# A change to a kernel

A Trainium2 kernel in raw Bass. Each change is traced through the code before it is run; then its result is given, and at the end why.

## The inputs

From the reference program:

~~~python
D_MODEL = 1024
BATCH = 1
SEQ = 256
DEPTH = 2
POOL_WINDOWS = (2, 4, 8, 16)
POOL_GROUP = 128
POOL_WIDTH = POOL_GROUP * len(POOL_WINDOWS)
ATTN_HEADS = 8
HEAD_DIM = 64
ATTN_WIDTH = ATTN_HEADS * HEAD_DIM
MOBA_BLOCK = 256
MOBA_TOPK = 3
Q_CHUNK = 64
RNN_BLOCKS = 10
RNN_BLOCK = 128
RNN_WIDTH = RNN_BLOCKS * RNN_BLOCK
RNN_CONV = 4
RG_C = 8.0
D_FF = 2816
FFN_CONV = 3
EPS = 1e-6
NEG_INF = -1e30
N_EVEN = (DEPTH + 1) // 2
N_ODD = DEPTH // 2
DEPTH_2 = 1
N_BRANCH = 4
D_MIX = D_MODEL // N_BRANCH
HEAD_A = 64
H_A = D_MIX // HEAD_A
LORA_W = 32
LORA_A = 32
LORA_V = 32
LORA_G = 64
LNX_EPS = 64e-5
CHUNK = 128
GROUP_B = 64
G_B = D_MIX // GROUP_B
CONV_K = 3
GROUP_D = 16
G_D = D_MIX // GROUP_D
N_STATE = 64
D_FF_2 = 4 * D_MODEL
LN_EPS = 1e-5
A_COLS = 3 * D_MIX + LORA_W + LORA_A + LORA_G
B_COLS = 2 * D_MIX
C_COLS = 3 * D_MIX
D_COLS = D_MIX
GATE_COLS = N_BRANCH * D_MODEL
OFF_B = A_COLS
OFF_C = OFF_B + B_COLS
OFF_D = OFF_C + C_COLS
OFF_G = OFF_D + D_COLS
def setup_inputs(seed=0):
    out = dict(first_inputs(seed))
    for name, value in second_inputs(seed + 1).items():
        if name != "x":
            out[name + "_2"] = value
    return out
def setup_inputs(seed=0):
    import zlib
    import numpy as np
    out = dict(_drawn_inputs(seed))
    spreads = {}
    factors = {'pa_q_gain': 5.107,
     'pa_k_gain': 5.546,
     'rg_conv_b': 2.992,
     'rg_b_a': 64.0,
     'rg_b_x': 47.717,
     'ffn_conv_b': 5.204,
     'rwkv_w2_2': 8.0,
     'rwkv_a0_2': 8.0,
     'rwkv_a2_2': 4.32,
     'rwkv_kk_2': 26.56,
     'rwkv_ka_2': 6.289,
     'rwkv_rk_2': 3.112,
     'rwkv_lnx_w_2': 8.0,
     'rwkv_lnx_b_2': 64.0,
     'sg_ln_w_2': 8.0,
     'sg_ln_b_2': 64.0,
     'sg_bs_2': 7.443,
     's5_a_re_2': 64.0,
     's5_a_im_2': 64.0,
     's5_b_re_2': 64.0,
     's5_b_im_2': 64.0,
     's5_c_re_2': 64.0,
     's5_c_im_2': 64.0,
     's5_log_dt_2': 64.0}
    for name, (base, spread) in spreads.items():
        noise = np.random.default_rng([zlib.crc32(name.encode()), seed]).standard_normal(out[name].shape)
        drawn = base * np.exp(spread * noise) if base else spread * noise
        out[name] = __import__('jax').numpy.asarray(drawn.astype(out[name].dtype))
    for name, factor in factors.items():
        out[name] = (out[name] * factor).astype(out[name].dtype)
    return out
~~~

## The kernel

This version passes the check below. Parts that the changes do not touch are left out, as marked.

~~~python
from contextlib import ExitStack
import concourse.bass as bass
import numpy as np
from concourse import mybir
F32 = mybir.dt.float32
F32R = mybir.dt.float32r
ALU = mybir.AluOpType
ACT = mybir.ActivationFunctionType
AX = mybir.AxisListType.X
MUL, ADD, SUB, MAX, MIN = ALU.mult, ALU.add, ALU.subtract, ALU.max, ALU.min
T = 256
TWO_PI = 6.283185307179586
# ... lines 13 to 150 left out
    def up(self, key, by=1):
        self.n += by
        self.at[key] = self.n
        return self.sem, by
    def alias(self, key):
        self.at[key] = self.n
    def wait_ge(self, e, key=None):
        if not Signal.dry:
            v, k = self.n if key is None else self.at[key], (id(e), id(self))
            if Signal.passed.get(k, 0) < v:
                Signal.passed[k] = v
                e.wait_ge(self.sem, v)
class Blank:
    def then_inc(self, *_):
        return self
# ... lines 166 to 169 left out
def build(nc, d, out):
    with ExitStack() as ctx:
        cnt = [0]
        def alloc(stack, name, shape, dt=F32):
            cnt[0] += 1
            return stack.enter_context(nc.sbuf_tensor(f"{name}_{cnt[0]}", shape, dt))
        def signal(name):
            return Signal(ctx.enter_context(nc.semaphore("s_" + name)))
        ps = [ctx.enter_context(nc.psum_tensor(f"ps{i}", [128, 512], F32)) for i in range(8)]
        cst = alloc(ctx, "cst", [128, NCONST])
        vec = alloc(ctx, "vec", [128, NVEC])
        x = alloc(ctx, "x", [128, 8, T])
        hh = alloc(ctx, "hh", [128, 8, T + 128], F32R)
        hl = alloc(ctx, "hl", [128, 8, T + 128], F32R)
        rw4 = alloc(ctx, "raw", [128, 4, T])
        raw = [rw4[:, i, :] for i in range(4)]
        alloc(ctx, "fill", [128, 80])
        whi = [alloc(ctx, f"whi{i}", [128, 8, 128], F32R) for i in range(NS)]
        st = ExitStack()
        ring = [alloc(st, f"ring{i}", [128, 8, 128]) for i in range(NR)]
        st.close()
        wlo = [alloc(ctx, f"wlo{i}", [128, 8, 128], F32R) for i in range(NR)]
        rst = alloc(ctx, "rst", [128, T])
# ... lines 193 to 199 stand in the diff
        mod = alloc(ctx, "mod", [128, 48])
        gsc = alloc(ctx, "gsc", [128, 2, 8])
        cf = alloc(ctx, "cf", [128, 8, 10])
        sc32 = alloc(ctx, "sc32", [128, 8, 32])
        mrow = alloc(ctx, "mrow", [128, 512])
# ... lines 205 to 207 left out
        sq = alloc(st, "sq", [128, 4, T])
# ... lines 209 to 263 left out
        lo_ = alloc(st, "lo", [128, T])
        omu, mid, en = (alloc(st, n, [128, 8]) for n in ("omu", "mid", "en"))
        s2 = ExitStack()
# ... lines 267 to 273 stand in the diff
        cb, cc_ = (alloc(s2, "c" + n, [128, 2, T]) for n in "bc")
        gu = alloc(s2, "gu", [128, 2, T])
        gv = alloc(s2, "gv", [128, 2, T])
        me = alloc(s2, "me", [128, 2, T])
        ws = alloc(s2, "ws", [128, 4, 128])
        bs_ = alloc(s2, "bs", [128, 4, 128])
        gvT = alloc(s2, "gvT", [128, 2, 256])
        alloc(s2, "fill", [128, 88])
        mgh = alloc(s2, "mgh", [128, 8, T], F32R)
        mgl = alloc(s2, "mgl", [128, 8, T], F32R)
        bd = alloc(s2, "bd", [128, 2, 2, 64])
        cd = alloc(s2, "cd", [128, 2, 8, 16])
        cc = alloc(s2, "cc", [128, 2, 8, 16])
        s2.close()
# ... lines 288 to 298 left out
        fk, fr = kr[:, 0:2, :], kr[:, 2:4, :]
        Bs, Ks = bks[:, 0:2, :], bks[:, 2:4, :]
        fv, fe = ve[:, 0:2, :], ve[:, 2:4, :]
        aa, ld = al_[:, 0:2, :], al_[:, 2:4, :]
# ... lines 303 to 305 left out
        fg, yb, yc, yd = (yin[:, 2 * n:2 * n + 2, :] for n in range(4))
# ... lines 307 to 310 left out
        def C(name, lo=0, hi=None):
            n = dict(CONSTS)[name]
            return cst[:, COFF[name] + lo:COFF[name] + (n if hi is None else hi)]
        def P(name, i=0, n=1):
            return vec[:, VOFF[name] + i:VOFF[name] + i + n]
# ... lines 316 to 318 left out
        cpar = [s5p[:, n, :] for n in range(20)]
# ... lines 320 to 335 left out
        gslot, turns, before, held = {}, 0, {}, [None] * 3
# ... lines 337 to 347 left out
        wab_in, lora_in, s5_in, sg_in, x_out = (signal(n) for n in ("wab_in", "lora_in", "s5_in", "sg_in", "x_out"))
# ... lines 349 to 351 left out
        mean, root, scaled, hhigh, hlow = (signal(n) for n in ("mean", "root", "scaled", "hhigh", "hlow"))
# ... lines 353 to 355 left out
        at_pe, at_act, at_dve, at_pool = signal("attn_pe"), signal("attn_act"), signal("attn_dve"), signal("attn_pool")
# ... lines 357 to 360 left out
        sg_pe, sg_act, sg_dve = signal("sg_pe"), signal("sg_act"), signal("sg_dve")
        s5_pe, s5_act, s5_dve, s5_pool = signal("s5_pe"), signal("s5_act"), signal("s5_dve"), signal("s5_pool")
        rw_pe, rw_act, rw_dve = signal("rwkv_pe"), signal("rwkv_act"), signal("rwkv_dve")
        fin, landed_late = signal("final"), signal("landed_late")
        where = {}
# ... lines 366 to 378 left out
        def tensor_program(e):
# ... lines 380 to 395 left out
            def give(key, s, ev):
                b = where[key]
                held.discard(b)
                freed[b] = s, ev
# ... lines 400 to 414 left out
            def project(w, ms, n):
                linear(w, ms, lambda k: (hh[:, k, 0:T], hl[:, k, 0:T]), 8, lambda k: hlow.wait_ge(e, (n, "scaled", k)))
# ... lines 417 to 476 left out
            def pool_attn():
# ... lines 478 to 511 left out
                def spread(g):
                    p = take(("b", g))
                    at_act.wait_ge(e, ("ivk", g))
                    for j in range(2):
                        for z in range(2):
                            t = mm(p[:, j * T + z * 128:j * T + z * 128 + 128], ivk[:, z, j, :], ident)
                    t.then_inc(*at_pe.up(("b", g)))
                    give(("b", g), at_dve, ("k", 2 * g + 1))
# ... lines 520 to 527 left out
                def pool_out(g):
                    p = take(("po", g))
                    at_pool.wait_ge(e, ("pool", g))
                    poolw_in.wait_ge(e, "all")
                    mm(p[:, 0:T], pw[:, g, :], vf[:, g, :]).then_inc(*at_pe.up(("po", g)))
                    give(("po", g), at_dve, ("pal", g))
                def scores(hd):
                    j, r = hd // 2, 64 * (hd % 2)
                    p = take(("s", hd))
                    qh, kh = qk[r:r + 64, j, :], qk[r:r + 64, 4 + j, :]
# ... lines 538 to 540 left out
                    mm(p[:, 128:384], qh[:, 128:256], kh).then_inc(*at_pe.up(("s", hd)))
# ... lines 542 to 560 left out
                part = {"N": sums, "B": spread, "S": scores, "P": lambda hd: None, "T": turn_p, "V": values, "O": values_of, "G": pool_out, "A": mod_step}
# ... lines 562 to 592 left out
            def rglru():
                def ri(m):
                    p = take(("ri", m))
                    wab_in.wait_ge(e, "all")
# ... lines 597 to 636 left out
            def y_of(m, n):
# ... lines 638 to 640 left out
                {0: rw_dve, 1: sg_dve, 2: sv_dve, 3: s5_act}[n].wait_ge(e, "y")
# ... lines 642 to 646 left out
            def mixers():
                def column(m):
# ... lines 649 to 652 left out
                    if m < 7:
                        give(("w_in", m), rw_dve, ("scaled" if m in lifted else "shift", m))
                    elif m < 11:
                        give(("w_in", m), sg_act, ("in", m - 7))
# ... lines 657 to 660 left out
                    else:
                        give(("w_in", m), s5_act, ("u", m - 17))
# ... lines 663 to 668 left out
                def sg():
                    p = take("sg_mean")
                    for j in range(2):
                        sg_act.wait_ge(e, ("in", 2 + j))
                        t = mm(p[:, 0:T], ones, gv[:, j, :], j == 0, j == 1)
                    t.then_inc(*sg_pe.up("mean"))
# ... lines 675 to 685 stand in the diff
                    for z in range(2):
                        for j in range(2):
                            t = e.transpose(p[:, (2 * z + j) * 128:(2 * z + j + 1) * 128], gv[:, j, z * 128:z * 128 + 128], ident)
                    t.then_inc(*sg_pe.up("turn"))
                    give("sg_turn", sg_act, "turn")
                    yield
                    for j in range(2):
                        p = take(("sg_mix", j))
                        sg_act.wait_ge(e, "turn")
                        sg_dve.wait_ge(e, "ws")
                        for v in range(2):
                            g = 2 * j + v
                            for z in range(2):
                                t = mm(p[64 * v:64 * v + 64, z * 128:z * 128 + 128], gvT[:, z, g * 64:g * 64 + 64], ws[:, g, :])
                        t.then_inc(*sg_pe.up(("mix", j)))
                        give(("sg_mix", j), sg_dve, ("mix", j))
                    yield
                def s5():
                    yield
                    def out(i):
                        hf = i // 4
                        p = ps[where["s5y", hf]] if i % 4 else take(("s5y", hf))
                        s5_dve.wait_ge(e, ("z", i))
                        for c in range(2):
                            t = mm(p[:, 0:T], cp[:, c, i, :], z5[:, i % 2, c, :], i % 4 == 0 and c == 0, i % 4 == 3 and c == 1)
                        t.then_inc(*s5_pe.up(("y", i)))
                        if i % 4 == 3:
                            give(("s5y", hf), s5_dve, ("y", hf))
# ... lines 714 to 720 stand in the diff
                        t.then_inc(*s5_pe.up(("in", i)))
                        give(("s5", i), s5_dve, ("turned", i))
                        if i:
                            out(i - 1)
# ... lines 725 to 727 left out
                def rwkv():
                    yield
                    names = ("lw", "la", "lg")
                    lw, la, lg = (take(n) for n in names)
                    lora_in.wait_ge(e, "all")
                    rw_act.wait_ge(e, "lg_in")
                    for j in range(2):
                        c, o = slice(j * 128, j * 128 + 128), slice(j * T, j * T + T)
                        mm(lw[:, o], lora[0:32, c], lo_[0:32, :])
                        mm(la[:, o], lora[32:64, c], lo_[32:64, :])
                        t = mm(lg[:, o], lora[64:128, c], lo_[64:128, :])
                    t.then_inc(*rw_pe.up("lora"))
                    for n in names:
                        give(n, rw_act, n)
                    yield
# ... lines 743 to 749 stand in the diff
                    p = take("bn")
                    rw_dve.wait_ge(e, "rk")
                    mm(p[:, 0:512], blk, fe).then_inc(*rw_pe.up("bn"))
# ... lines 753 to 859 left out
                    mm(p[:, :], blk, fe).then_inc(*rw_pe.up("ln_var"))
# ... lines 861 to 901 left out
        def scalar_program(e):
            split = [0]
            ada = [0]
            def act(o, i, func, scale=1.0, bias=0.0, acc=None):
                return e.activation(o, i, func, bias=bias, scale=scale, accum_out=acc)
# ... lines 907 to 1007 left out
            def pool_attn():
# ... lines 1009 to 1031 left out
                def spread(g):
                    at_dve.wait_ge(e, ("iv", g))
                    if g:
                        at_pe.wait_ge(e, ("b", 0))
                    for z in range(2):
                        i = iv[:, g, z * 8:z * 8 + 8].rearrange("p (j s) -> p j s", j=2)[:, :, 2:4].unsqueeze(3).to_broadcast([128, 2, 2, 64])
                        t = act(ivk[:, z, :, :].rearrange("p j (s d) -> p j s d", s=2), i, ACT.Copy)
                    t.then_inc(*at_act.up(("ivk", g)))
# ... lines 1040 to 1058 left out
                part = {"N": sums, "B": spread, "S": scores, "P": lambda hd: None, "T": turn_p, "V": values, "O": values_of, "G": pool_out, "A": mod_step}
# ... lines 1060 to 1109 left out
            def rglru():
                stat.wait_ge(e, 2)
                e.dma_start(wab[:, :, :], d["rg_wab"]).then_inc(*wab_in.up("all", 16))
                h_tiles(2)
                def last_tap(m):
                    if m < 3:
                        rg_dve.wait_ge(e, ("lift", m))
                    act(xr[:, m, :], xl[:, m, :] if m < 3 else out_of("rg_w_in", m + 10), ACT.Identity, P("rg_cw", 30 + m), P("rg_cb", m)).then_inc(*rg_act.up(("x", m)))
# ... lines 1118 to 1132 left out
                def roots(g):
                    a_, b_ = FOURS[g]
                    rg_dve.wait_ge(e, ("size", g))
                    act(xr[:, a_:b_, :], xr[:, a_:b_, :], ACT.Sqrt).then_inc(*rg_act.up(("root", g)))
# ... lines 1137 to 1141 left out
                def high_of_y(m):
                    rg_dve.wait_ge(e, ("y", m))
                    act(yh[:, m:m + 2, :], gate[:, m:m + 2, :], ACT.Copy).then_inc(*rg_act.up(("yh", m)))
# ... lines 1145 to 1152 left out
                for m in range(10):
                    feed(tail("rg_w_in", m))
                    if m < 5:
                        act(gate[:, m, :], out_of("rg_w_in", m), ACT.Copy).then_inc(*rg_act.up(("gate", m)))
# ... lines 1157 to 1181 left out
            def mixers():
                stat.wait_ge(e, 4)
                consts_in.wait_ge(e, "all")
# ... lines 1185 to 1189 left out
                def column(m):
                    feed(tail("w_in", m))
                    if m < 7:
                        o = lo_[:, :] if m == 6 else (fr, fk, fv)[m // 2][:, m % 2, :]
                        rw_dve.wait_ge(e, ("lift", m) if m in lifted else "omu")
                        act(o, lifted[m] if m in lifted else out_of("w_in", m), ACT.Copy, omu[:, m:m + 1]).then_inc(*rw_act.up(("mix", m)))
                    elif m < 11:
                        act((gu, gv)[(m - 7) // 2][:, (m - 7) % 2, :], out_of("w_in", m), ACT.Gelu_apprx_tanh).then_inc(*sg_act.up(("in", m - 7)))
                    elif m < 15:
                        act((cb, cc_)[(m - 11) // 2][:, (m - 11) % 2, :], out_of("w_in", m), ACT.Copy).then_inc(*sv_act.up(("in", m - 11)))
                    elif m < 17:
                        j = m - 15
                        sv_dve.wait_ge(e, ("cx", j))
                        act(yc[:, j, :], cc_[:, j, :], ACT.Identity, P("cw", 4 + j)).then_inc(*sv_act.up(("tap", j)))
                    else:
                        act(yd[:, m - 17, :], out_of("w_in", m), ACT.Copy).then_inc(*s5_act.up(("u", m - 17)))
                def merge(m, n):
                    c = 19 + 8 * n + m
                    feed(tail("w_in", c))
                    if n == 0:
                        s5_dve.wait_ge(e, ("turned back", m))
# ... lines 1211 to 1222 left out
                        through.wait_ge(e, c)
                        act(gt[j], ps[where["yw", m, n]][:, T:2 * T], ACT.Sigmoid).then_inc(*mx_act.up(("glu", m)))
                def gather_branches(m):
                    feed(number["yw", m, 0])
# ... lines 1227 to 1241 stand in the diff
                        s5_dve.wait_ge(e, ("y", hf))
                        act(yd[:, hf, :], yd[:, hf, :], ACT.Gelu_apprx_tanh).then_inc(*s5_act.up("y"))
                    yield
                def rwkv():
                    rw_dve.wait_ge(e, ("shift", 6))
# ... lines 1247 to 1249 left out
                    rw_pe.wait_ge(e, "lora")
                    for j in range(2):
                        o = slice(j * T, j * T + T)
                        act(ld[:, j, :], ps[where["lw"]][:, o], ACT.Sigmoid, bias=P("w0", j)).then_inc(*rw_act.up(("lw", j)))
# ... lines 1254 to 1259 stand in the diff
                    act(en[:, :], en[:, :], ACT.Exp).then_inc(*rw_act.up("en"))
                    act(Rt[:, :, :], cs[:, :, :], ACT.Exp).then_inc(*rw_act.up("rt"))
                    rw_dve.wait_ge(e, "ld")
                    rw_act.wait_ge(e, "rt")
# ... lines 1264 to 1269 stand in the diff
                    yield
                    yield
                    sv_dve.wait_ge(e, "y")
                    for nm, dst in (("b", BT), ("k", KT), ("v", VT)):
                        rw_pe.wait_ge(e, ("T", nm))
                        act(dst[:, :, :], ps[where["T", nm]][:, 0:512].rearrange("p (z c) -> p z c", z=2), ACT.Copy).then_inc(*rw_act.up(("T", nm)))
# ... lines 1276 to 1278 left out
                    for lv in range(1, 6):
                        for z in range(2):
                            rw_pe.wait_ge(e, ("Q", lv, z))
                            act(Q[:, z, :, :], ps[where["Q", lv, z]][:, :].rearrange("p (h t) -> p h t", h=4), ACT.Copy).then_inc(*rw_act.up(("Q", lv, z)))
                        yield
                        yield
                    for z in range(2):
                        rw_pe.wait_ge(e, ("U0", z))
                        act(U0[:, z, :], ps[where["U0", z]][:, 0:256], ACT.Copy).then_inc(*rw_act.up(("U0", z)))
                    yield
                    for c in range(4):
# ... lines 1290 to 1293 left out
                        act(SA[rows, z, :], ps[where["SA", c]][rows, 0:256], ACT.Copy).then_inc(*rw_act.up(("SA", c)))
# ... lines 1295 to 1297 left out
                    for j in range(2):
                        rw_pe.wait_ge(e, ("o", j))
                        act(o_[:, j, :], ps[where["wkv", j]][:, 0:T], ACT.Copy).then_inc(*rw_act.up(("o", j)))
# ... lines 1301 to 1303 left out
                    act(fe, fe, ACT.Sqrt).then_inc(*rw_act.up("ln_root"))
# ... lines 1305 to 1317 left out
            def relu_ffn():
                stat.wait_ge(e, 5)
                h_tiles(5)
                def high_of(m):
                    ff_act.wait_ge(e, (2, "sq", m))
                    act(hid2h[:, m, :], zz[:, m % 4, :], ACT.Copy).then_inc(*ff_act.up((2, "hi", m)))
                for m in range(32):
# ... lines 1325 to 1334 left out
                    act(r, r, ACT.Square).then_inc(*ff_act.up((2, "sq", m)))
# ... lines 1336 to 1339 left out
            e.dma_start(vec[:, 0:32], d["vec"][:, 0:32]).then_inc(*gains_in.up("all", 16))
            at_dve.wait_ge(e, "dummy")
            act(dmy[:, 0:1], dmy[:, 0:1], ACT.Sqrt).then_inc(*at_act.up("dummy"))
            gains_in.wait_ge(e, "all")
            for m in range(8):
                xin[m // 4].wait_ge(e, m // 4)
                high_of_h(0, m)
                if m == 3:
                    feed(-1 - AHEAD)
                    e.dma_start(cst[:, 0:384], d["cst"][:, 0:384]).then_inc(*ones_in.up("all", 16))
                    e.dma_start(vec[:, 32:], d["vec"][:, 32:]).then_inc(*vecs_in.up("all", 16))
# ... lines 1351 to 1357 left out
            vecs_in.wait_ge(e, "all")
# ... lines 1359 to 1367 left out
        def vector_program(e):
            split = [0]
            ada = {"n": 0, "late": None}
            def tt(o, a, b, op):
                return e.tensor_tensor(o, a, b, op)
            def ts(o, a, s1, s2, op0, op1=None):
                return e.tensor_scalar(o, a, s1, None, op0) if s2 is None else e.tensor_scalar(o, a, s1, s2, op0, op1)
            def stt(o, a, s, b, op0, op1):
                return e.scalar_tensor_tensor(out=o, in0=a, scalar=s, in1=b, op0=op0, op1=op1)
# ... lines 1377 to 1393 left out
            def stats(n):
                stat.wait_ge(e, n)
                ts(rst[:, :], ps[where["stat", n]][:, 0:T], 1.0 / 1024, 1e-6, MUL, ADD).then_inc(*mean.up(n))
                root.wait_ge(e, n)
                e.reciprocal(rst[:, :], rst[:, :]).then_inc(*mean.up(("rst", n)))
            def low_of_h(n, m):
                if n > 3 and m == 0:
                    sh = mod[:, 24 * (n - 4):24 * (n - 4) + 8].unsqueeze(2).to_broadcast([128, 8, 2])
                    hhigh.wait_ge(e, (n, "shift"))
                    low_of(hl[:, :, T:T + 2], sh, hh[:, :, T:T + 2]).then_inc(*hlow.up((n, "shift")))
                hhigh.wait_ge(e, (n, m))
                stt(hl[:, m, 0:T], x[:, m, :], gain(n, m), hh[:, m, 0:T].bitcast(F32), MUL, SUB).then_inc(*hlow.up((n, m)))
            def h_tiles(n):
                stats(n)
                mean.wait_ge(e, ("rst", n))
                for k in range(10):
                    if k < 8:
                        r = raw[k % 4][:, :]
                        if k > 3:
                            hlow.wait_ge(e, (n, "scaled", k - 4))
# ... lines 1414 to 1547 left out
            def pool_attn():
# ... lines 1549 to 1580 left out
                def spread(g):
                    at_pe.wait_ge(e, ("b", g))
                    for v in range(2):
                        j = 2 * g + v
                        at_act.wait_ge(e, ("qk", 4 + j))
                        tt(qk[:, 4 + j, :], ps[where["b", g]][:, v * T:v * T + T], qk[:, 4 + j, :], MUL).then_inc(*at_dve.up(("k", j)))
# ... lines 1587 to 1610 left out
                part = {"N": sums, "B": spread, "S": scores, "P": softmax, "T": lambda hd: None, "V": lambda: None, "O": values_of, "G": pool_out, "A": mod_step}
# ... lines 1612 to 1620 left out
            def decay():
# ... lines 1622 to 1637 left out
                ts(c[3], c[2], 1.0 / 17, 1.0 / 15, MUL, ADD).then_inc(*rg_dve.up("c3"))
                for n in (13, 11, 9, 7, 5, 3, 1):
# ... lines 1640 to 1642 left out
                    ts(c[3], c[3], 1.0 / n, None, ADD).then_inc(*rg_dve.up("c3"))
# ... lines 1644 to 1646 left out
                stt(c[3], c[3], 2.0, c[0], MUL, ADD).then_inc(*rg_dve.up("c3"))
                rg_dve.wait_ge(e)
                ts(c[5], c[3], 8.0, None, MUL).then_inc(*rg_dve.up("cf"))
                yield
            decays = decay()
            def conv_ffn(l):
# ... lines 1653 to 1658 left out
                def taps(z, nm, m, src, slot):
                    ff_act.wait_ge(e, (l, nm, slot))
                    stt(z[:, slot % 3, 1:], src[:, 0:T - 1], P(f"ffn_cw{l}", 44 + m), z[:, slot % 3, 1:], MUL, ADD).then_inc(*ff_dve.up((l, nm, "mid", slot)))
                    ff_dve.wait_ge(e)
                    stt(z[:, slot % 3, 2:], src[:, 0:T - 2], P(f"ffn_cw{l}", m), z[:, slot % 3, 2:], MUL, ADD).then_inc(*ff_dve.up((l, nm, slot)))
# ... lines 1664 to 1687 left out
                def also(m):
# ... lines 1689 to 1693 left out
                    if l == 1 and m == 0:
                        for n, nm in enumerate(("norm_mix2", "norm_ffn2")):
                            ada_dve.wait_ge(e)
                            stt(gsc[:, n, :], mod[:, 24 * n + 8:24 * n + 16], 1.0, P(nm, 0, 8), ADD, MUL).then_inc(*ada_dve.up("gsc"))
                residual(2 * l + 2, f"ffn_w_out{l}", 22, also)
            def rglru():
                stat.wait_ge(e, 2)
                def taps(m):
                    src = xl[:, m, :] if m < 3 else out_of("rg_w_in", m + 10)
                    rg_act.wait_ge(e, ("x", m))
                    for s in (1, 2, 3):
                        stt(xr[:, m, s:], src[:, 0:T - s], P("rg_cw", (3 - s) * 10 + m), xr[:, m, s:], MUL, ADD).then_inc(*rg_dve.up(("x", m, s)))
                        rg_dve.wait_ge(e)
                    rg_dve.alias(("x", m))
                def decline(m):
                    rg_act.wait_ge(e, ("r", m))
                    rg_dve.wait_ge(e, "cf")
                    ts(rr[:, m, :], rr[:, m, :], cfr[5][:, m:m + 1], None, MUL).then_inc(*rg_dve.up(("decline", m)))
                def size(g):
# ... lines 1713 to 1719 left out
                    stt(xr[:, a_:b_, :], s_, 1.0, xr[:, a_:b_, :], ADD, MUL).then_inc(*rg_dve.up(("size", g)))
                def inputs(g):
                    a_, b_ = FOURS[g]
                    rg_pool.wait_ge(e, ("ix", b_ - 1))
                    rg_act.wait_ge(e, ("root", g))
# ... lines 1725 to 1779 left out
                        low_of_h(3, 7)
                    feed(number["rg_w_out", 0, k])
            def mixers():
# ... lines 1783 to 1788 stand in the diff
                    lift(lifted[m], 4, i).then_inc(*rw_dve.up(("scaled", m)))
                    rw_dve.wait_ge(e)
                    shifted.wait_ge(e)
                    ts(lifted[m], lifted[m], shw[:, i:i + 1], None, ADD).then_inc(*rw_dve.up(("lift", m)))
                def column(m):
                    feed(tail("w_in", m))
                    if m < 7:
                        o = lo_[:, :] if m == 6 else (fr, fk, fv)[m // 2][:, m % 2, :]
# ... lines 1797 to 1799 left out
                        stt(o[:, 1:], p[:, 0:T - 1], P("mu", m), o[:, 1:], MUL, ADD).then_inc(*rw_dve.up(("shift", m)))
                    elif 14 < m < 17:
# ... lines 1802 to 1807 left out
                        for s in (1, 2):
                            stt(y[:, s:], ci[:, 0:T - s], P("cw", (2 - s) * 2 + j), y[:, s:], MUL, ADD).then_inc(*sv_dve.up(("tap", j, s)))
# ... lines 1810 to 1832 left out
                def gather_branches(m):
# ... lines 1834 to 1839 left out
                    mx_dve.wait_ge(e)
                    tt(g, g, pm[:, m, :], ADD).then_inc(*mx_dve.up(("merged", m)))
                    for k in {0: (), 7: (6, 7)}.get(m, (m - 1,)):
# ... lines 1843 to 1859 stand in the diff
                    for j in range(2):
                        stt(gv[:, j, :], gv[:, j, :], P("sglw", j), me[:, 0, :], MUL, MUL).then_inc(*sg_dve.up(("norm", j)))
# ... lines 1862 to 1867 stand in the diff
                        sg_pe.wait_ge(e, ("mix", j))
                        tt(yb[:, j, :].rearrange("p (z t) -> p z t", z=2), ps[where["sg_mix", j]][:, 0:T].rearrange("p (z t) -> p z t", z=2),
                           bs_[:, j, :].unsqueeze(1).to_broadcast([128, 2, 128]), ADD).then_inc(*sg_dve.up(("mix", j)))
                    sg_dve.wait_ge(e)
                    sg_act.wait_ge(e, ("in", 1))
                    tt(yb, yb, gu[:, :, :], MUL).then_inc(*sg_dve.up("y"))
# ... lines 1874 to 1884 stand in the diff
                    par_dve.wait_ge(e)
# ... lines 1886 to 1905 stand in the diff
                    for i in range(8):
                        p = ps[where["s5", i]][:, 0:512].rearrange("p (c t) -> p c t", c=2)
                        mg = s5p[:, 2, i:i + 1].to_broadcast([128, T])
                        s5_pe.wait_ge(e, ("in", i))
                        s5_dve.wait_ge(e)
                        tt(wa, p, twice(cosT, i), MUL).then_inc(*s5_dve.up(("by cos", i)))
                        tt(wb, p, twice(sinT, i), MUL).then_inc(*s5_dve.up(("turned", i)))
                        s5_dve.wait_ge(e)
                        tt(wa[:, 0, :], wa[:, 0, :], wb[:, 1, :], ADD).then_inc(*s5_dve.up(("vr", i)))
                        tt(wa[:, 1, :], wa[:, 1, :], wb[:, 0, :], SUB).then_inc(*s5_dve.up(("vi", i)))
                        s5_dve.wait_ge(e)
                        e.tensor_tensor_scan(wb[:, 0, :], mg, wa[:, 0, :], 0.0, MUL, ADD).then_inc(*s5_dve.up(("sr", i)))
                        e.tensor_tensor_scan(wb[:, 1, :], mg, wa[:, 1, :], 0.0, MUL, ADD).then_inc(*s5_dve.up(("si", i)))
                        s5_dve.wait_ge(e)
                        tt(wa, wb, twice(cosT, i), MUL).then_inc(*s5_dve.up(("s by cos", i)))
                        s5_dve.wait_ge(e)
                        tt(wb, wb, twice(sinT, i), MUL).then_inc(*s5_dve.up(("turned back", i)))
                        s5_dve.wait_ge(e)
                        if i > 1:
                            s5_pe.wait_ge(e, ("y", i - 2))
                        tt(z5[:, i % 2, 0, :], wa[:, 0, :], wb[:, 1, :], SUB).then_inc(*s5_dve.up(("zr", i)))
                        tt(z5[:, i % 2, 1, :], wa[:, 1, :], wb[:, 0, :], ADD).then_inc(*s5_dve.up(("z", i)))
                        if i == 4:
                            s5_pe.wait_ge(e, ("y", 3))
                            stt(yd[:, 0, :], yd[:, 0, :], P("s_d", 0), ps[where["s5y", 0]][:, 0:T], MUL, ADD).then_inc(*s5_dve.up(("y", 0)))
                        yield
                    s5_pe.wait_ge(e, ("y", 7))
                    stt(yd[:, 1, :], yd[:, 1, :], P("s_d", 1), ps[where["s5y", 1]][:, 0:T], MUL, ADD).then_inc(*s5_dve.up(("y", 1)))
                    yield
                def rwkv():
                    def own(key, t):
                        t.then_inc(*rw_dve.up(key))
                        rw_dve.wait_ge(e)
# ... lines 1939 to 1945 left out
                    own("lw", ts(ld, ld, -0.6065306597126334, None, MUL))
                    e.tensor_tensor_scan(cs[:, 0, :], C("smask"), ld[:, 0, :], 0.0, MUL, ADD)
                    own("cs", e.tensor_tensor_scan(cs[:, 1, :], C("smask"), ld[:, 1, :], 0.0, MUL, ADD))
                    c4 = cs[:, :, :].rearrange("p j (c t) -> p (j c) t", t=64)
                    own("mid", e.tensor_copy(mid[:, :].unsqueeze(2), c4[:, :, 31:32]))
                    own("cs", tt(c4, c4, mid[:, :].unsqueeze(2).to_broadcast([128, 8, 64]), SUB))
                    own("en", e.tensor_copy(en[:, :].unsqueeze(2), c4[:, :, 63:64]))
                    m4, e4 = mid[:, :].rearrange("p (j c) -> p j c", j=2), en[:, :].rearrange("p (j c) -> p j c", j=2)
                    tt(e4[:, :, 0:3], e4[:, :, 0:3], m4[:, :, 1:4], ADD).then_inc(*rw_dve.up("en"))
                    tt(ld, cs[:, :, :], ld, SUB).then_inc(*rw_dve.up("ld"))
                    yield
                    kh = At
# ... lines 1958 to 1964 stand in the diff
                    own("inv", e.reciprocal(fe, fe))
# ... lines 1966 to 1974 stand in the diff
                    stt(kh[:, :, :], kh[:, :, :], -1.0, ld, MUL, MUL).then_inc(*rw_dve.up("at"))
                    tt(Rt[:, :, :], Rt[:, :, :], fr, MUL).then_inc(*rw_dve.up("rt"))
                    tt(Bs, Bs, cs[:, :, :], MUL).then_inc(*rw_dve.up("bs"))
                    own("ks", tt(Ks, fk, cs[:, :, :], MUL))
# ... lines 1979 to 1983 left out
                    for z in range(2):
                        if z == 0:
                            sg_dve.wait_ge(e, "y")
# ... lines 1987 to 1990 left out
                        if z == 1:
                            rw_dve.wait_ge(e)
                            for y in range(2):
                                tt(Y[:, y, :, :], NL[:, y, :, :], bc("ident"), ADD).then_inc(*rw_dve.up(("Y", 0, y)))
                                own(("Xl", y), tt(X[:, y, :, :], N[:, y, :, :], bc("l0"), MUL))
# ... lines 1996 to 2038 left out
                    ts(fe, halves(ps[where["ln_var"]]), 1.0 / 64, 64e-5, MUL, ADD).then_inc(*rw_dve.up("ln_var"))
# ... lines 2040 to 2059 left out
            def relu_ffn():
# ... lines 2061 to 2066 left out
                    low_of(hid2l[:, m, :], zz[:, m % 4, :], hid2h[:, m, :]).then_inc(*ff_dve.up((2, "lo", m)))
                for m in range(32):
                    feed(tail("ffn_w1", m))
                    if m:
# ... lines 2071 to 2076 stand in the diff
            gains_in.wait_ge(e, "all")
            for m in range(8):
                low_of_h(0, m)
                if m == 3:
# ... lines 2081 to 2087 left out
            vecs_in.wait_ge(e, "all")
# ... lines 2089 to 2098 left out
            for k in range(8):
                stt(x[:, k, :], x[:, k, :], P("final_g", k), rst[:, :], MUL, MUL).then_inc(*fin.up(k))
        def gpsimd_program(e):
# ... lines 2102 to 2106 left out
            def pooled(g):
# ... lines 2108 to 2119 left out
                e.tensor_tensor(vf[:, g, :], cur[:, 16:], u[:, g, 16:], SUB).then_inc(*at_pool.up(("pool", g)))
# ... lines 2121 to 2123 left out
            pool_in.wait_ge(e, "all")
# ... lines 2125 to 2127 left out
                pooled(g)
            add_squares(1)
            add_squares(2)
            for m in range(10):
# ... lines 2132 to 2137 stand in the diff
        def sync_program(e):
            for m in range(2):
                e.dma_start(x[:, 4 * m:4 * m + 4, :], d["xT"][:, 4 * m:4 * m + 4, :]).then_inc(*xin[m].up(m, 16))
            for n, (w, m, k, nk) in enumerate(order):
# ... lines 2142 to 2151 left out
                if n == 0:
                    e.dma_start(dst[:, 0:4, :], src[:, 0:4, :]).then_inc(*landed[0].up(0, 16))
                    e.dma_start(dst[:, 4:, :], src[:, 4:, :]).then_inc(*landed_late.up("all", 16))
                else:
                    e.dma_start(dst, src).then_inc(*landed[i].up(n, 16))
            for m in (0, 2, 4, 6):
                fin.wait_ge(e, m + 1)
                e.dma_start(out[:, m:m + 2, :], x[:, m:m + 2, :]).then_inc(*x_out.up("all", 16))
            x_out.wait_ge(e, "all")
# ... lines 2161 to 2246 left out
~~~

## The check

Each version is built for the chip and then run in the instruction-level simulator with its race detector on. The run must end, and the outputs must be finite and agree with the reference within bounds. A version can fail by a data race, a semaphore race, a deadlock, NaN or inf, wrong values, a read of memory that it has not written, or a refusal by the build. The simulator fills memory that was never written with NaN and refuses most reads of bytes that still belong to an earlier tile. The race detector takes semaphore waits and drains, with what follows from them, as order. Queue order serves between TensorE's matmuls and transposes, except in the row-tile case below; on another engine it does not order a compute instruction's write after an earlier compute instruction's read, whatever the distance. It also counts as data races, when nothing orders them, two engines on one PSUM bank and 32-partition quadrant, reads included; two matmuls from different row tiles of one tiling mode into one bank and quadrant; and two Pool instructions in which different Q7 cores both read or both write the same 16 partitions, the cores being counted from each operand's start partition. A wait on an engine's compute instruction covers its earlier compute instructions. Most reads of SBUF or PSUM bytes last written under another tensor's name are refused, padding included.

## Change 1, to the kernel above

~~~diff
--- before.py
+++ after.py
@@ -193,7 +193,7 @@
         sqa = alloc(ctx, "sqa", [128, T])
         sqt = alloc(ctx, "sqt", [128, 3, T])
         shw = alloc(ctx, "shw", [128, 3])
-        dmy = alloc(ctx, "dmy", [128, 2])
+        dmy = alloc(ctx, "dmy", [128, 4])
         cosT = alloc(ctx, "cosT", [128, 8, T])
         sinT = alloc(ctx, "sinT", [128, 8, T])
         s5p = alloc(ctx, "s5p", [128, 20, 8])
@@ -267,7 +267,8 @@
         KT, VT = (alloc(s2, n, [128, 2, 256]) for n in ("KT", "VT"))
         N, NR_, MK = (alloc(s2, n, [128, 2, 4, 128]) for n in ("N", "NR", "MK"))
         bp = alloc(s2, "bp", [128, 2, 2, 8, 64])
-        cp = alloc(s2, "cp", [128, 2, 8, 128])
+        cpf = alloc(s2, "cp", [128, 2208])
+        cp = cpf[:, 0:2048].rearrange("p (c i t) -> p c i t", c=2, i=8)
         z5 = alloc(s2, "z", [128, 2, 2, T])
         s2.close()
         s2 = ExitStack()
@@ -675,11 +676,11 @@
                     give("sg_mean", sg_dve, "mean")
                     yield
                     p = take("sg_var")
-                    sg_dve.wait_ge(e, "sq")
+                    sg_act.wait_ge(e, "sq")
                     for j in range(2):
                         t = mm(p[:, 0:T], ones, yb[:, j, :], j == 0, j == 1)
                     t.then_inc(*sg_pe.up("var"))
-                    give("sg_var", sg_dve, "var")
+                    give("sg_var", sg_act, "root")
                     yield
                     p = take("sg_turn")
                     sg_dve.wait_ge(e, "norm")
@@ -714,7 +715,7 @@
                     for i in range(8):
                         hf, a = i // 4, 2 * (i % 4)
                         p = take(("s5", i))
-                        s5_dve.wait_ge(e, "bp")
+                        s5_act.wait_ge(e, "bp")
                         s5_act.wait_ge(e, ("u", hf))
                         for c in range(2):
                             t = mm(p[:, c * T:c * T + T], bp[:, c, hf, a:a + 2, :], yd[:, hf, :])
@@ -743,7 +744,7 @@
                     yield
                     yield
                     p = take("kk")
-                    rw_dve.wait_ge(e, "kksq")
+                    rw_act.wait_ge(e, "kksq")
                     mm(p[:, 0:512], blk, fe).then_inc(*rw_pe.up("kk"))
                     give("kk", rw_act, "kk")
                     yield
@@ -1227,15 +1228,20 @@
                     mx_dve.wait_ge(e, ("merged", m))
                     act(mgh[:, m, :], ga[:, m, :], ACT.Copy).then_inc(*mx_act.up(("mh", m)))
                 def sg():
-                    yield
-                    sg_dve.wait_ge(e, "var")
-                    act(me[:, 0, :], me[:, 0, :], ACT.Sqrt).then_inc(*sg_act.up("root"))
+                    sg_dve.wait_ge(e, "centred")
+                    act(yb, gv[:, :, :], ACT.Square).then_inc(*sg_act.up("sq"))
+                    yield
+                    sg_pe.wait_ge(e, "var")
+                    act(me[:, 0, :], ps[where["sg_var"]][:, 0:T], ACT.Sqrt, 1.0 / 256, dmy[:, 2:3]).then_inc(*sg_act.up("root"))
                     yield
                     sg_pe.wait_ge(e, "turn")
                     act(gvT[:, :, :], ps[where["sg_turn"]][:, :].rearrange("p (z c) -> p z c", z=2), ACT.Copy).then_inc(*sg_act.up("turn"))
                     yield
                     yield
                 def s5():
+                    s5_in.wait_ge(e, "b")
+                    for g in range(8):
+                        act(bp[:, :, :, g, :], bd[:, :, :, :], ACT.Copy, C("bmask", g, g + 1)).then_inc(*s5_act.up("bp"))
                     for _ in range(9):
                         yield
                     for hf in range(2):
@@ -1254,6 +1260,10 @@
                         act(aa[:, j, :], ps[where["la"]][:, o], ACT.Sigmoid, bias=P("a0", j)).then_inc(*rw_act.up(("la", j)))
                     rw_act.alias("lw")
                     rw_act.alias("la")
+                    hlow.wait_ge(e, (4, "scaled", 7))
+                    rw_act.wait_ge(e, "la")
+                    for j in range(2):
+                        act(rw4[:, j, :], aa[:, j, :], ACT.Identity, P("ka", j), cpar[16][:, j:j + 1]).then_inc(*rw_act.up("ka"))
                     act(fg, ps[where["lg"]][:, 0:512].rearrange("p (j t) -> p j t", j=2), ACT.Copy).then_inc(*rw_act.up("lg"))
                     yield
                     rw_dve.wait_ge(e, "en")
@@ -1264,6 +1274,9 @@
                     act(cs[:, :, :], cs[:, :, :], ACT.Exp, -1.0).then_inc(*rw_act.up("cs"))
                     act(ld, ld, ACT.Exp).then_inc(*rw_act.up("ld"))
                     yield
+                    rw_dve.wait_ge(e, ("shift", 3))
+                    for j in range(2):
+                        act(fe[:, j, :], fk[:, j, :], ACT.Square, P("kk", j)).then_inc(*rw_act.up("kksq"))
                     yield
                     rw_pe.wait_ge(e, "kk")
                     act(fe, ps[where["kk"]][:, 0:512].rearrange("p (j t) -> p j t", j=2), ACT.Sqrt).then_inc(*rw_act.up("kk"))
@@ -1783,6 +1796,7 @@
                 h_tiles(4)
                 stat.wait_ge(e, 4)
                 consts_in.wait_ge(e, "all")
+                ts(cpar[16][:, 0:2], P("ka", 0, 2), -1.0, 1.0, MUL, ADD)
                 ts(omu[:, 0:7], P("mu", 0, 7), -1.0, 1.0, MUL, ADD)
                 ts(omu[:, 7:8], P("mu", 0, 1), 0.0, None, MUL).then_inc(*rw_dve.up("omu"))
                 for i, (_, m) in enumerate(EARLY[4]):
@@ -1843,17 +1857,11 @@
                         mx_act.wait_ge(e, ("mh", k))
                         low_of(mgl[:, k, :], ga[:, k, :], mgh[:, k, :]).then_inc(*mx_dve.up(("ml", k)))
                 def sg():
-                    sg_in.wait_ge(e, "all")
-                    tt(ws[:, :, :], ws[:, :, :], C("sgm").unsqueeze(1).to_broadcast([128, 4, 128]), MUL).then_inc(*sg_dve.up("ws"))
                     sg_pe.wait_ge(e, "mean")
                     ts(me[:, 0, :], ps[where["sg_mean"]][:, 0:T], 1.0 / 256, None, MUL).then_inc(*sg_dve.up("mean"))
                     sg_dve.wait_ge(e)
                     tt(gv[:, :, :], gv[:, :, :], me[:, 0, :].unsqueeze(1).to_broadcast([128, 2, T]), SUB).then_inc(*sg_dve.up("centred"))
-                    sg_dve.wait_ge(e)
-                    tt(yb, gv[:, :, :], gv[:, :, :], MUL).then_inc(*sg_dve.up("sq"))
-                    yield
-                    sg_pe.wait_ge(e, "var")
-                    ts(me[:, 0, :], ps[where["sg_var"]][:, 0:T], 1.0 / 256, 1e-5, MUL, ADD).then_inc(*sg_dve.up("var"))
+                    yield
                     sg_act.wait_ge(e, "root")
                     e.reciprocal(me[:, 0, :], me[:, 0, :]).then_inc(*sg_dve.up("inv"))
                     sg_dve.wait_ge(e)
@@ -1862,6 +1870,8 @@
                         sg_dve.wait_ge(e)
                         ts(gv[:, j, :], gv[:, j, :], P("sglb", j), None, ADD).then_inc(*sg_dve.up("norm"))
                     yield
+                    sg_in.wait_ge(e, "all")
+                    tt(ws[:, :, :], ws[:, :, :], C("sgm").unsqueeze(1).to_broadcast([128, 4, 128]), MUL).then_inc(*sg_dve.up("ws"))
                     yield
                     sg_act.wait_ge(e, "turn")
                     for j in range(2):
@@ -1874,11 +1884,6 @@
                     yield
                 def s5():
                     s5_in.wait_ge(e, "all")
-                    bm = C("bmask").unsqueeze(2).to_broadcast([128, 8, 64])
-                    for c in range(2):
-                        for hf in range(2):
-                            tt(bp[:, c, hf, :, :], bd[:, c, hf, :].unsqueeze(1).to_broadcast([128, 8, 64]), bm, MUL).then_inc(*s5_dve.up("bp"))
-                    yield
                     qre = s5p[:, 4, :].unsqueeze(2).to_broadcast([128, 8, 16])
                     qim = s5p[:, 5, :].unsqueeze(2).to_broadcast([128, 8, 16])
                     cr, ci = cd[:, 0, :, :], cd[:, 1, :, :]
@@ -1886,20 +1891,23 @@
                     tt(cc[:, 0, :, :], cr, qre, MUL).then_inc(*s5_dve.up("c"))
                     tt(cc[:, 1, :, :], ci, qim, MUL).then_inc(*s5_dve.up("c"))
                     s5_dve.wait_ge(e)
-                    tt(cc[:, 0, :, :], cc[:, 0, :, :], cc[:, 1, :, :], SUB).then_inc(*s5_dve.up("c"))
+                    s5_pool.wait_ge(e, "zero")
+                    def spread(c, hf, v):
+                        q = 1024 * c + 512 * hf + 16 * v
+                        return cpf[64 * v:64 * v + 64, q:q + 640].rearrange("p (j s) -> p j s", j=4)[:, :, 0:16]
+                    def part(a, c, hf, v):
+                        return a[64 * v:64 * v + 64, c, 4 * hf:4 * hf + 4, :]
+                    for hf in range(2):
+                        for v in range(2):
+                            tt(spread(0, hf, v), part(cc, 0, hf, v), part(cc, 1, hf, v), SUB).then_inc(*s5_dve.up("cp"))
                     s5_dve.wait_ge(e)
                     tt(cc[:, 1, :, :], cr, qim, MUL).then_inc(*s5_dve.up("c"))
-                    s5_dve.wait_ge(e)
                     tt(cd[:, 0, :, :], ci, qre, MUL).then_inc(*s5_dve.up("c"))
                     s5_dve.wait_ge(e)
-                    stt(cc[:, 1, :, :], cc[:, 1, :, :], -1.0, cd[:, 0, :, :], MUL, SUB).then_inc(*s5_dve.up("c"))
-                    s5_dve.wait_ge(e)
-                    cm = C("cmask").rearrange("p (j g) -> p j g", j=4)
-                    for c in range(2):
-                        for i in range(8):
-                            m = cm[:, i % 4, :].unsqueeze(2).to_broadcast([128, 8, 16])
-                            s = cc[:, c, i, :].unsqueeze(1).to_broadcast([128, 8, 16])
-                            tt(cp[:, c, i, :].rearrange("p (g c) -> p g c", g=8), s, m, MUL).then_inc(*s5_dve.up("cp"))
+                    for hf in range(2):
+                        for v in range(2):
+                            stt(spread(1, hf, v), part(cc, 1, hf, v), -1.0, part(cd, 0, hf, v), MUL, SUB).then_inc(*s5_dve.up("cp"))
+                    yield
                     def twice(a, i):
                         return a[:, i, :].unsqueeze(1).to_broadcast([128, 2, T])
                     wa, wb = rw4[:, 0:2, :], rw4[:, 2:4, :]
@@ -1958,7 +1966,6 @@
                     rw_dve.wait_ge(e, ("shift", 3))
                     ts(kh[:, 0, :], fk[:, 0, :], P("kk", 0), None, MUL)
                     own("kh", ts(kh[:, 1, :], fk[:, 1, :], P("kk", 1), None, MUL))
-                    own("kksq", tt(fe, kh[:, :, :], kh[:, :, :], MUL))
                     yield
                     rw_act.wait_ge(e, "kk")
                     own("norm", ts(fe, fe, 1e-12, None, MAX))
@@ -1966,9 +1973,8 @@
                     own("kh", tt(kh[:, :, :], kh[:, :, :], fe, MUL))
                     rw_act.wait_ge(e, "la")
                     own("b", tt(Bs, kh[:, :, :], aa, MUL))
-                    ts(aa[:, 0, :], aa[:, 0, :], 1.0, P("ka", 0), SUB, MUL)
-                    own("aa", ts(aa[:, 1, :], aa[:, 1, :], 1.0, P("ka", 1), SUB, MUL))
-                    own("k", stt(fk, aa, 1.0, fk, ADD, MUL))
+                    rw_act.wait_ge(e, "ka")
+                    own("k", tt(fk, rw4[:, 0:2, :], fk, MUL))
                     stt(fe[:, 0, :], fr[:, 0, :], P("rk", 0), fk[:, 0, :], MUL, MUL)
                     own("rk", stt(fe[:, 1, :], fr[:, 1, :], P("rk", 1), fk[:, 1, :], MUL, MUL))
                     rw_act.wait_ge(e, "ld")
@@ -2071,6 +2077,8 @@
                         low_of_hid(m - 1)
                 low_of_hid(31)
                 residual(6, "ffn_w2", 32)
+            e.memset(dmy[:, 2:3], 1e-5).then_inc(*at_dve.up("eps5"))
+            e.memset(dmy[:, 3:4], 1e-6).then_inc(*at_dve.up("eps6"))
             e.memset(dmy[:, 0:1], 1.0).then_inc(*at_dve.up("dummy"))
             e.memset(dmy[:, 1:2], TWO_PI / 4).then_inc(*par_dve.up("quarter turn"))
             e.memset(raw[0], 0.0).then_inc(*at_dve.up("zeros"))
@@ -2132,6 +2140,7 @@
                 rg_act.wait_ge(e, ("i", m))
                 e.tensor_tensor(ii[:, m, :], ii[:, m, :], xr[:, m, :], MUL).then_inc(*rg_pool.up(("ix", m)))
             add_squares(3)
+            e.memset(cpf[:, :], 0.0).then_inc(*s5_pool.up("zero"))
             add_squares(4)
             add_squares(5)
             add_squares(6)
~~~

### Trace

1. Hunks in order.
- `dmy` goes from 2 to 4 columns.
- `cp` becomes a view of the new `cpf` [128, 2208]; `z5` moves up by 160 floats.
- PE sg: the "sq" wait and the release of `sg_var` move to `sg_act`.
- PE s5: the "bp" wait moves to `s5_act`. PE rwkv: "kksq" moves to `rw_act`.
- ACT sg: Square into `yb`, Sqrt out of PSUM with bias `dmy[:, 2:3]`. ACT s5: eight Copies build `bp` after `s5_in` "b".
- ACT rwkv: "ka" into `rw4[:, j, :]`, and Square into `fe`.
- DVE mixers: `cpar[16]` is written. DVE sg: square and variance removed, `ws` masking later.
- DVE s5: `bp` removed, `cp` built by `spread`, one wait removed between the `cc` and `cd` products, the yield moved.
- DVE rwkv: `kksq` and the `aa` rewrite removed; "k" reads `rw4`.
- DVE start: two memsets. Pool: memset of `cpf` between `add_squares(3)` and `add_squares(4)`.

2. Does the bias column hold a value before ACT reads it? The memsets "eps5" and "eps6" precede "dummy" on DVE, and ACT executes `at_dve.wait_ge(e, "dummy")` at its start. That wait covers the earlier instructions. Column 3 has no reader in the printed lines.

3. Do the `spread` indices reproduce the mask? q = 1024c + 512hf + 16v, and with s = 160 the block j starts at q + 160j. In `cp`, tile i = 4hf + j starts at 1024c + 512hf + 128j, so the block sits at column 32j + 16v, group 2j + v.
- First, c=0, hf=0, v=0: 0, 160, 320, 480, which are tiles 0 to 3, groups 0, 2, 4, 6.
- Middle, c=0, hf=1, v=0: 512, 672, 832, 992, tiles 4 to 7.
- Last, c=1, hf=1, v=1: q = 1552, the last block is 2032:2048, and the slice ends at 2192 of 2208.
This matches two groups of 64 states per tile. Both sides are [64, 4, 16], starting at partition 64v.

4. Which bytes does the larger `cpf` share? In floats from the `s2` base: `KT`, `VT` 0:1024, `N`, `NR_`, `MK` to 4096, `bp` to 6144, `cpf` to 8352, `z5` to 9376. In the second layout, `mgl` ends at 8280, `bd` is 8280:8536, `cd` to 8792, `cc` to 9048. So the memset of `cpf` covers the first 72 floats of `bd`. If the load of `bd` is issued after a wait for stat 4, it follows `add_squares(4)`, hence the memset. The load's line is left out, as are the layouts of the earlier phases. Nothing printed makes this a fault. The padding of `cpf` is never read.

5. ACT sg. Square waits for "centred" and PE waits for `sg_act` "sq". The Sqrt waits for `sg_pe` "var", so its write to `me` comes after the DVE read in "centred" through the chain. The slot is released at "root", the last read of the bank. DVE rewrites `gv` after "root", hence after the Square read it. Scale 1/256 with bias 1e-5 gives the earlier value.

6. ACT s5. `bp[:, :, :, g, :]` and `bd` are both [128, 2, 2, 64], and the scale is a [128, 1] column of "bmask". PE waits for `s5_act` "bp", whose last value covers all eight Copies. The wait on `s5_in` "b" needs a key that is recorded in left-out lines. If another load shares that semaphore in flight, an intermediate value could be met by either; the Trainium skill's DMA page warns of exactly that. The issuing lines are not visible, so this stays a possibility.

7. ACT rwkv "ka". The wait on `hlow` (4, "scaled", 7) covers earlier readers of `raw`, and `rw_act` "la" covers `aa`. `cpar[16]` is written by DVE ahead of "omu", and `rw_dve` ("shift", 6) is later, so it is covered. a·ka + (1 − ka) equals 1 + (a − 1)·ka, the removed arithmetic. DVE waits for "ka" before the product. The s5 loop also uses `rw4`, but the interleaving lines are left out.

8. Square into `fe`: `fk` is ready at ("shift", 3). DVE rewrites `fk` only after `rw_act` "kk", a later ACT instruction. The PE wait follows its producer to ACT.

9. DVE s5, instruction by instruction. `cr, ci = cd[:, 0, :, :], cd[:, 1, :, :]`. The products into `cc[:, 0]` and `cc[:, 1]` are followed by a wait. The four `spread(0, ...)` instructions read both halves of `cc`, and a wait follows them. Then:
`tt(cc[:, 1, :, :], cr, qim, MUL).then_inc(*s5_dve.up("c"))`
`tt(cd[:, 0, :, :], ci, qre, MUL).then_inc(*s5_dve.up("c"))`.
The first may overwrite `cc[:, 1]`, since its readers were waited for.

10. Does the second write anything that the first still reads? The first reads `cr`, which is `cd[:, 0, :, :]` on all 128 partitions. The second writes `cd[:, 0, :, :]`, the same 128 floats per partition. The old code had `s5_dve.wait_ge(e)` between these lines, and the diff removes it. No other wait or drain stands between them. The next `s5_dve.wait_ge(e)` comes after both. The check states that, outside TensorE, queue order does not order a write after an earlier read. The outputs differ (`cc[:, 1]` and `cd[:, 0]`), but that does not help: the conflict is the first one's input against the second one's output. This is an unordered write after read on every schedule.

11. The remaining places. `stt(spread(1, ...))` follows a wait and reads `cc[:, 1]` and `cd[:, 0]`. Its four destinations are disjoint. PE reaches `cp` through `s5_dve` ("z", i), which is later. `z5` now covers `cd` and `cc`, but waits lie between their reads and its first write. For `ws`, PE still waits for "ws".

12. Weighing. The pair in step 10 is certain, printed in full and independent of hidden lines. The values would likely still be right, since both instructions stream elements in the same order, so the detector is what should object. The "b" key (a semaphore race or a build error) and the overlap of `cpf` with `bd` depend on left-out lines and rank below. The forecast is a data race on `cd[:, 0]` between two VectorE instructions.

Verdict before the run: it fails with a data race (chance of passing: 7 in 100).

### Result

The version failed with a semaphore race.

~~~text
SemaphoreRace: Activation (I-2284) waits for semaphore $110 s_s5_in >= 16, which can be met by Activation (I-2137) (incremented it to 16) and also by Activation (I-2138) (incremented it to 32): on hardware the wait may pass after either.
~~~

## Trying a fix

Step 6 found this: I-2284 waits for `s_s5_in` >= 16 (key "b"), which either Activation increment, I-2137 to 16 or I-2138 to 32, can meet. Waiting for "all", as VectorE does, counts both. Step 10's missing wait between the `cc` and `cd` products is restored too.

~~~diff
--- before.py
+++ after.py
@@ -1240,5 +1240,5 @@
                     yield
                 def s5():
-                    s5_in.wait_ge(e, "b")
+                    s5_in.wait_ge(e, "all")
                     for g in range(8):
                         act(bp[:, :, :, g, :], bd[:, :, :, :], ACT.Copy, C("bmask", g, g + 1)).then_inc(*s5_act.up("bp"))
@@ -1903,4 +1903,5 @@
                     s5_dve.wait_ge(e)
                     tt(cc[:, 1, :, :], cr, qim, MUL).then_inc(*s5_dve.up("c"))
+                    s5_dve.wait_ge(e)
                     tt(cd[:, 0, :, :], ci, qre, MUL).then_inc(*s5_dve.up("c"))
                     s5_dve.wait_ge(e)
~~~

The full count can be met only when both loads have landed, so the ambiguity goes. The restored VectorE wait orders the read of `cd[:, 0]` before its overwrite. Neither line adds an increment or any space, and the loads do not depend on `bp`, so no deadlock is expected. The remaining risk lies in left-out lines: who uses the bytes under the early `cpf` memset, and how the `rw4` users interleave. Chance of passing: 75 in 100.

The patched version passed the check.

The pass confirms that the wait for "all" cures the reported race; the patched version was not run on a chip. It gives up an overlap: the Copies now also await the second load. That "all" counts both loads, and that neither depends on `bp`, rests on left-out lines. The wait restored between the `cc` and `cd` products was not tested alone, so no run proves that it was needed.

## Why change 1 failed

By the Trainium skill's DMA page, a transfer counts by 16 because its engines finish independently, so a later transfer's early completions can fill an earlier one's count. Before the change `bp` was built on VectorE behind `s5_in.wait_ge(e, "all")`. A chip could be harmed: the Copies could read stale parts of `bd`, if, as the key's name suggests, the load counted first is the one of `bd`; its line is left out. The `cd` pair breaks a separate rule: queue order does not order a write after an earlier read there.

The trace in hindsight. Step 6 met the fault and set it aside: "The issuing lines are not visible, so this stays a possibility." Printed code carried more. The changed program waits for "b" in ACT and for "all" in DVE, and `alias` and `up` give each key a value of one counter. Two keys on one DMA semaphore suggest two loads, so the lower value is likely an intermediate one. Step 12 also offered a build error over that key, which the message excludes.

Step 12 then ranked the `cd` pair first as "certain", as if the only fully printed fault had to be the first reported. The ACT wait stands at the head of its `s5`, before its first `yield`, and had to be weighed as such. Step 10's finding is sound under the check's rule, and the patched version has that wait again; the `cd` pair alone was not run. Step 11's "`z5` now covers `cd` and `cc`" misleads: by step 4's numbers it covered both before the change too, and it now starts at 8352, inside `bd`.

To carry over. When a wait asks for less than the full count of a DMA semaphore, check whether a later DMA on it is ordered after that wait, or after the completion of the DMAs that the wait counts. If it is ordered after neither, the lower count does not prove that the earlier transfers have landed.
